# A change to a kernel

A Trainium2 kernel in Tile. Each change is traced through the code before it is run; then its result is given, and at the end why.

## The inputs

From the reference program:

~~~python
D_MODEL = 1024
BATCH = 1
SEQ = 256
DEPTH = 2
CTX_LEN = 256
GRID_W = 64
N_EVEN = (DEPTH + 1) // 2
N_ODD = DEPTH // 2
RMS_EPS = 1e-6
ADA_STD = 0.5 * D_MODEL ** -0.5
A_HEADS = 4
A_DK = 128
A_DV = 128
A_CHUNK = 64
A_WIDTH = A_HEADS * A_DV
B_GROUPS = 4
B_CH = 128
B_CHUNK = 128
B_WIDTH = B_GROUPS * B_CH
MIX_WIDTH = A_WIDTH + B_WIDTH
EVEN_IN = 3 * A_HEADS * A_DK + 2 * A_WIDTH + 2 * B_WIDTH
C_HEADS = 8
C_NOPE = 128
C_ROPE = 64
C_V = 128
C_QRANK = 384
C_KVRANK = 256
C_IN = C_QRANK + C_KVRANK + C_ROPE
Q_BLOCK = 128
ROPE_THETA = 10000.0
ATTN_SCALE = (C_NOPE + C_ROPE) ** -0.5
M_GROUPS = 4
M_PER_GROUP = 8
M_EXPERTS = M_GROUPS * M_PER_GROUP
M_TOPK = 2
M_FF = 512
M_ROWS = 256
kernel_name = 'hybrid_hgrn2_gmlp_mla_hmoe_dit'
_drawn_inputs = setup_inputs
def setup_inputs(seed: int = 0) -> dict:
    key = jax.random.key(seed)
    ks = iter(jax.random.split(key, 32))
    nrm = lambda shape, s: jax.random.normal(next(ks), shape, jnp.float32) * s
    gain = lambda shape: 1.0 + nrm(shape, 0.01)
    D = D_MODEL
    return {
        'x': nrm((BATCH, SEQ, D), 1.0),
        'c': nrm((BATCH, D), 1.0),
        'ctx': nrm((BATCH, CTX_LEN, D), 1.0),
        'c_ctx': nrm((D,), 1.0),
        'ada_w': nrm((DEPTH, D, 6 * D), ADA_STD),
        'ada_b': nrm((DEPTH, 6 * D), 0.01),
        'norm_mix_g': gain((DEPTH, D)),
        'norm_ffn_g': gain((DEPTH, D)),
        'ev_w_in': nrm((N_EVEN, D, EVEN_IN), D ** -0.5),
        'ev_lb_logits': nrm((N_EVEN + 1, A_HEADS * A_DK), 0.1),
        'ev_onorm_g': gain((N_EVEN, A_DV)),
        'ev_sgu_g': gain((N_EVEN, B_WIDTH)),
        'ev_w_s': nrm((N_EVEN, B_GROUPS, B_CHUNK, B_CHUNK), B_CHUNK ** -0.5),
        'ev_b_s': 1.0 + nrm((N_EVEN, B_GROUPS, B_CHUNK), 0.01),
        'ev_w_out': nrm((N_EVEN, MIX_WIDTH, D), MIX_WIDTH ** -0.5),
        'od_w_in': nrm((N_ODD, D, C_IN), D ** -0.5),
        'od_q_norm_g': gain((N_ODD, C_QRANK)),
        'od_w_uq': nrm((N_ODD, C_QRANK, C_HEADS * (C_NOPE + C_ROPE)), C_QRANK ** -0.5),
        'od_kv_norm_g': gain((N_ODD, C_KVRANK)),
        'od_w_ukv': nrm((N_ODD, C_KVRANK, C_HEADS * (C_NOPE + C_V)), C_KVRANK ** -0.5),
        'od_w_out': nrm((N_ODD, C_HEADS * C_V, D), (C_HEADS * C_V) ** -0.5),
        'moe_w_r1': nrm((DEPTH, D, M_GROUPS), D ** -0.5),
        'moe_b_r1': nrm((DEPTH, M_GROUPS), 0.01),
        'moe_w_r2': nrm((DEPTH, M_GROUPS, D, M_PER_GROUP), D ** -0.5),
        'moe_b_r2': nrm((DEPTH, M_GROUPS, M_PER_GROUP), 0.01),
        'moe_w_gu': nrm((DEPTH, M_EXPERTS, D, 2 * M_FF), D ** -0.5),
        'moe_w_dn': nrm((DEPTH, M_EXPERTS, M_FF, D), M_FF ** -0.5),
        'final_g': gain((D,)),
    }
def setup_inputs(seed=0):
    import zlib
    import numpy as np
    out = dict(_drawn_inputs(seed))
    spreads = {}
    factors = {'ctx': 2.858,
     'ada_b': 3.233,
     'norm_mix_g': 6.736,
     'norm_ffn_g': 5.628,
     'ev_lb_logits': 3.142,
     'ev_onorm_g': 8.0,
     'ev_sgu_g': 8.0,
     'ev_b_s': 8.0,
     'od_q_norm_g': 22.312,
     'od_kv_norm_g': 37.821,
     'moe_b_r1': 7.78,
     'moe_b_r2': 8.0,
     'final_g': 38.539}
    for name, (base, spread) in spreads.items():
        noise = np.random.default_rng([zlib.crc32(name.encode()), seed]).standard_normal(out[name].shape)
        drawn = base * np.exp(spread * noise) if base else spread * noise
        out[name] = __import__('jax').numpy.asarray(drawn.astype(out[name].dtype))
    for name, factor in factors.items():
        out[name] = (out[name] * factor).astype(out[name].dtype)
    return out
~~~

## The kernel

This version passes the check below. Parts that the changes do not touch are left out, as marked.

~~~python
from contextlib import ExitStack
import concourse.bass as bass
import concourse.tile as tile
from concourse import mybir
F32 = mybir.dt.float32
BF = mybir.dt.bfloat16
F32R = mybir.dt.float32r
I32 = mybir.dt.int32
AF = mybir.ActivationFunctionType
OP = mybir.AluOpType
AX = mybir.AxisListType
PSUM = bass.MemoryType.PSUM
DRAM = bass.MemoryType.DRAM
D = 1024
EPS = 1e-6
# ... lines 16 to 22 stand in the diff
    dbg = dbg or {}
    def open_wxa(l, n):
        wst = ExitStack()
        return wst, [wst.enter_context(tc.tile_pool(name=f"wxa{l}", bufs=n, side="right", reuse_waits="tile"))] * n
    consts = ctx.enter_context(tc.tile_pool(name="consts", bufs=1))
    wpa = ctx.enter_context(tc.tile_pool(name="wpa", bufs=2))
    wpb = ctx.enter_context(tc.tile_pool(name="wpb", bufs=2))
    dram = ctx.enter_context(tc.tile_pool(name="dram", bufs=1, space=DRAM))
    sm = ctx.enter_context(tc.tile_pool(name="sm", bufs=2))
    mm = nc.tensor.matmul
    tp = nc.tensor.transpose
    act = nc.scalar.activation
    V = nc.vector
    def dump(name, t):
        if name in dbg:
            nc.gpsimd.dma_start(dbg[name], t)
    nc.scalar.preload_act_table_set("natural_log_exp_and_others")
    xcp = ctx.enter_context(tc.tile_pool(name="xcp", bufs=1, reuse_waits="tile"))
    xx, xctx = consts.tile([128, 2, D], F32, name="xx"), xcp.tile([128, 2, D], F32, name="w")
    xs = [xx[:, 0], xx[:, 1], xctx[:, 0], xctx[:, 1]]
    for t in range(4):
        src = I["x"][0] if t < 2 else I["ctx"][0]
        nc.sync.dma_start(xs[t], src[(t % 2) * 128:(t % 2 + 1) * 128, :])
    iota = consts.tile([128, 128], F32, name="iota")
    nc.gpsimd.iota(iota, pattern=[[1, 128]], base=1, channel_multiplier=0, allow_small_or_imprecise_dtypes=True)
    ident = consts.tile([128, 128], F32, name="ident")
    nc.gpsimd.iota(ident, pattern=[[1, 128]], base=0, channel_multiplier=-1, allow_small_or_imprecise_dtypes=True)
    before = consts.tile([128, 128], BF, name="before")
    V.tensor_scalar(before, ident, 0.0, None, op0=OP.is_gt)
    V.tensor_scalar(ident, ident, 0.0, None, op0=OP.is_equal)
    ones = consts.tile([128, 128], BF, name="ones")
    V.memset(ones, 1.0)
    class Ps:
        def __init__(self, st, name, nacc, nbt, nad=0, ngu=0, ndn=0):
            self.pool = st.enter_context(tc.tile_pool(name=name, bufs=1, space=PSUM, reuse_waits="tile"))
            self.n = {"mm": nacc, "bt": nbt, "ad": nad, "gu": ngu, "dn": ndn}
        def __call__(self, tag, shape=(128, 512)):
            return self.pool.tile(list(shape), F32, name=tag, bufs=self.n[tag])
    def sigmoid_of(e, bound=True):
        if bound:
            V.tensor_scalar(e, e, 1.0e19, None, op0=OP.min)
        act(e, e, AF.Ln, bias=1.0)
        act(e, e, AF.Exp, scale=-1.0)
    def rsqrt(ss, n, inv, base=None):
        v = sm.tile([128, 8], F32, name="rs_v", bufs=4)[:, :n]
        y = sm.tile([128, 8], F32, name="rs_y", bufs=6)[:, :n]
        a = sm.tile([128, 8], F32, name="rs_a", bufs=4)[:, :n]
        if base is None:
            V.tensor_scalar(v, ss, inv, EPS, op0=OP.mult, op1=OP.add)
        else:
            V.scalar_tensor_tensor(v, ss, inv, base, op0=OP.mult, op1=OP.add)
        act(y, v, AF.Ln)
        act(y, y, AF.Exp, scale=-0.5)
        V.tensor_tensor(a, y, y, op=OP.mult)
        V.tensor_tensor(a, a, v, op=OP.mult)
        V.tensor_scalar(a, a, -0.5, 1.5, op0=OP.mult, op1=OP.add)
        V.tensor_tensor(y, y, a, op=OP.mult)
        return y
    def junk_of(n):
        return sm.tile([128, 512], BF, name="junk", bufs=1)[:, 0:n]
    def rstd_of(t, width, inv, junk=None):
        ss = sm.tile([128, 1], F32, name="ss", bufs=4)
        act(junk_of(width) if junk is None else junk, t, AF.Square, accum_out=ss)
        return rsqrt(ss, 1, inv)
    def split(src, H, L, eng=None):
        act(H, src, AF.Copy)
        (eng or V).tensor_tensor(L, src, H, op=OP.subtract)
    def mm3(out, lh, ll, rh, rl, start, stop):
        mm(out, lh, rh, start=start, stop=False, skip_group_check=True)
        mm(out, lh, rl, start=False, stop=False, skip_group_check=True)
        return mm(out, ll, rh, start=False, stop=stop, skip_group_check=True)
# ... lines 94 to 103 left out
    class Router:
        def __init__(self, l, NT, rs, cp, Q, eng=nc.gpsimd):
            self.l, self.NT, self.Q = l, NT, Q
            self.hs = [None] * NT
# ... lines 108 to 118 left out
            fill = lambda t, pattern, base, cm: nc.gpsimd.iota(t, pattern=pattern, base=base, channel_multiplier=cm,
# ... lines 120 to 124 left out
            self.cm = rs.tile([128, NT, 32], F32, name="cm")
            self.wsel = rs.tile([128, NT, 32], F32, name="wsel")
            self.nb = rs.tile([128, 32], F32, name="nb")
            self.nx = rs.tile([128, 1], I32, name="nx")
            self.Mb = rs.tile([128, NT, 32], BF, name="Mb")
            self.lg = cp.tile([128, NT, 40], F32, name="lg")
            self.v0 = cp.tile([128, NT], F32, name="v0")
        def fold(self, cp):
            C, l = self.NT // 2, self.l
# ... lines 134 to 139 left out
            for c in range(C):
# ... lines 141 to 149 left out
                self.wA.append(wA)
                self.bS.append(bS)
        def half(self, t):
            ss = sm.tile([128, 1], F32, name="ss", bufs=4)
            act(junk_of(512), xs[t][:, 0:512], AF.Square, accum_out=ss)
            V.tensor_scalar(self.v0[:, t:t + 1], ss, 1.0 / D, EPS, op0=OP.mult, op1=OP.add)
        def tile(self, t):
            cp, Q, c = self.cp, self.Q, t // 2
            ss = sm.tile([128, 1], F32, name="ss", bufs=4)
            act(junk_of(512), xs[t][:, 512:1024], AF.Square, accum_out=ss)
            rstd = rsqrt(ss, 1, 1.0 / D, self.v0[:, t:t + 1])
            xT = self.hp.tile([128, KC, 128], F32, name=self.hn, bufs=2)
            xv = xs[t].rearrange("t (p k) -> t k p", k=KC)
            for kk in range(2):
                p = Q("bt", (128, 4, 128))
                for k in range(4):
                    tp(p[:, k, :], xv[:, kk * 4 + k, :], ident)
                act(xT[:, kk * 4:kk * 4 + 4, :], p, AF.Copy)
            pl = Q("bt")
            for k in range(KC):
                mm(pl[:, 0:40], xT[:, k, :], self.wA[c][:, k, :], start=k == 0, stop=k == KC - 1)
            V.scalar_tensor_tensor(self.lg[:, t, :], pl[:, 0:40], rstd, self.bS[c], op0=OP.mult, op1=OP.add)
            return rstd
        def rows(self, t, rstd, hs, A=None, S=None):
            self.hs[t] = hs
            if A is None:
# ... lines 176 to 179 left out
                h2 = self.hp.tile([128, D], F32, name=self.hn, bufs=2)
# ... lines 181 to 183 left out
            h2 = self.cp.tile([128, D], F32, name="h2", bufs=2)
# ... lines 185 to 189 left out
        def route(self, t0, t1):
            NT, cp, Q, lg, l = t1 - t0, self.cp, self.Q, self.lg[:, t0:t1], self.l
            ts = slice(t0, t1)
            def small(shape, name, dt=F32):
                return cp.tile([128, NT] + shape, dt, name=f"{name}{t0}")
            def first_hot(x, m, name):
                q = small([5, 8], name)
                e = [128, 5 * NT, 8]
# ... lines 198 to 214 left out
            def chosen(dst, h):
                for i in range(NT):
# ... lines 217 to 220 left out
            for i in range(NT):
# ... lines 222 to 226 left out
            V.scalar_tensor_tensor(cm, prk[:, 0:NT, :], 1.0, Mb[:, ts], op0=OP.add, op1=OP.mult)
            ge = small([4], "gex")
            V.tensor_tensor(ge, lg[:, :, 0:4], m1[:, :, 0:1].to_broadcast([128, NT, 4]), op=OP.subtract)
# ... lines 230 to 240 left out
            V.tensor_tensor(w1, w1, gs.to_broadcast([128, NT, 5]), op=OP.mult)
            V.tensor_tensor(w2, w1, w2, op=OP.mult)
            for h, w in ((hb, w1), (h2, w2)):
                src = h1 if h is hb else h2
                V.tensor_tensor(h.rearrange("p t g e -> p (t g) e"), src.rearrange("p t g e -> p (t g) e"),
                                w.rearrange("p t g -> p (t g)")[:, :, None].to_broadcast([128, NT * 5, 8]), op=OP.mult)
            V.tensor_tensor(fl(hw), fl(hb), fl(h2), op=OP.add)
            chosen(self.wsel[:, ts], hw)
        def blocks(self, cp, Q):
            pc = Q("bt")
            for u in range(self.NT):
                mm(pc[:, 0:32], ones, self.Mb[:, u, :], start=u == 0, stop=u == self.NT - 1)
# ... lines 253 to 260 left out
    def load(src, pool, eng=nc.sync):
        r = []
        for i in range(src.shape[0] // 512):
            w = pool.tile([128, 4, src.shape[1]], F32, name="w")
            mark["load"] = eng.dma_start(w, src[i * 512:(i + 1) * 512, :].rearrange("(k p) n -> p k n", p=128))
            r.append(w)
        return r
    mod = dram.tile([2, 6, 2, D], F32, name="mod")
    def even_layer(HL, main):
        pst = ExitStack()
        P = Ps(pst, "ps0", 4, 3, 1)
        W_in, W_out = I["ev_w_in"][0], I["ev_w_out"][0]
        rs = main.enter_context(tc.tile_pool(name="rs0", bufs=1, reuse_waits="tile"))
        ast = ExitStack()
        ap = ast.enter_context(tc.tile_pool(name="ada", bufs=1))
        with ExitStack() as st:
# ... lines 277 to 281 left out
            for i, (src, n) in enumerate(((I["c"][0], 8), (I["c_ctx"], 8), (I["norm_mix_g"][0], 8), (I["ada_b"][0, 0:2 * D], 16))):
# ... lines 283 to 295 left out
            nc.gpsimd.iota(sbi, pattern=[[1, 24], [0, 2]], base=0, channel_multiplier=-1,
# ... lines 297 to 303 left out
            nc.gpsimd.iota(jp, pattern=[[1, 128]], base=0, channel_multiplier=-1, allow_small_or_imprecise_dtypes=True)
# ... lines 305 to 320 left out
            def ada_chunk(l, c, w, cols=None):
                g, half = divmod(c, 2)
                pa = P("ad")
                for k in range(KC):
                    for j in range(4):
                        mm(pa[32 * j:32 * j + 32, 0:128], cst[:, k, :], w[k // 4][:, k % 4, j * 128:(j + 1) * 128],
                           start=k == 0, stop=cols is not None and k == KC - 1, skip_group_check=True)
                r = ap.tile([128, 128], F32, name="ada_r", bufs=2)
                if cols is not None:
# ... lines 330 to 353 left out
            dg0 = rp.tile([128, D], BF, name="sq", bufs=1)
            for t in range(4):
                V.tensor_scalar(dg[:, t, :], ident, rstd_of(xs[t], D, 1.0 / D, dg0), None, op0=OP.mult)
# ... lines 357 to 385 left out
            def load_head(h, pool):
                r = []
                for i in range(2):
                    w = pool.tile([128, 4, 4, 128], F32, name="w")
                    for part in range(4):
                        nc.sync.dma_start(w[:, :, part, :],
                                          W_in[i * 512:(i + 1) * 512, part * 512 + h * 128:part * 512 + (h + 1) * 128]
                                          .rearrange("(k p) n -> p k n", p=128))
                    r.append(w)
# ... lines 395 to 397 left out
            def ada_ahead(pool=wpb):
                if todo:
                    l, c = todo.pop(0)
                    adaq.append((l, c, ada_load(l, c, pool)))
            def ada_next():
                ada_chunk(*adaq.pop(0))
                ada_ahead()
            def between(k, nxt, first=False):
                if k in ((4, 6) if first else (1, 4)) and adaq:
                    ada_next()
                if k == 4 and nxt is not None:
                    ahead.append(nxt())
            def proj(aH, aL, nxt, pre=None):
                w = ahead.pop(0)
                acc = [P("mm") for _ in range(4)]
                for k in range(KC):
                    if pre is not None:
                        pre(k)
                    WH = mp.tile([128, 512], F32R, name="WH", bufs=4)
                    WL = mp.tile([128, 512], F32R, name="WL", bufs=4)
# ... lines 418 to 420 left out
                    between(k, nxt, pre is not None)
# ... lines 422 to 431 left out
            with tc.issue_after(mark["load"].ins):
# ... lines 433 to 440 left out
                R = Router(0, 4, rs, ap, P, nc.sync)
# ... lines 442 to 471 left out
            def head_proj(h, nxt):
                w = ahead.pop(0)
                acc = [P("mm") for _ in range(4)]
                for k in range(KC):
                    WH = mp.tile([128, 512], F32R, name="WH", bufs=4)
                    WL = mp.tile([128, 512], F32R, name="WL", bufs=4)
# ... lines 478 to 495 left out
            def gla(h):
                qT, f, v = H.pop(h)
# ... lines 498 to 630 left out
            ahead.append(load(W_out[:, 512:1024], wxa[-1]))
# ... lines 632 to 641 left out
            w = ahead.pop(0)
            acc0 = [P("mm") for _ in range(4)]
            for k in range(KC):
                cat_split(k)
                WH = mp.tile([128, 512], F32R, name="WH", bufs=4)
                WL = mp.tile([128, 512], F32R, name="WL", bufs=4)
# ... lines 648 to 652 left out
        with ExitStack() as st:
            cp = st.enter_context(tc.tile_pool(name="out0", bufs=1, reuse_waits="tile"))
# ... lines 655 to 659 left out
                    g_ = mod[0, 2, t // 2]
                    gates[half] = cp.tile([128, 512], F32, name="gate", bufs=2)
                    nc.scalar.dma_start(gates[half], bass.AP(tensor=g_.tensor, offset=g_.offset + half * 512,
                                                            ap=[[0, 128], [1, 512]]))
                y = cp.tile([128, 512], F32, name="ymix", bufs=2)
                V.tensor_tensor(y, p, gates[half], op=OP.mult)
                (V if half else nc.gpsimd).tensor_tensor(xs[t][:, hs], xs[t][:, hs], y, op=OP.add)
            gates = {}
            R.fold(cp)
            ada_ahead(wpa)
            for t in range(4):
                residual(t, 0, acc0[t])
            rows, w, WH, WL = {}, ahead[0], [], []
            for t in range(4):
                c = t // 2
                if t % 2 == 0:
                    rows[c] = (bcast_row(cp, mod[0, 4, c], D, "rA"), bcast_row(cp, mod[0, 3, c], D, "rS"))
                acc = P("mm")
                for k in range(KC):
                    if t == 0:
                        WH.append(cp.tile([128, 512], F32R, name=f"WH{k}"))
                        WL.append(cp.tile([128, 512], F32R, name=f"WL{k}"))
                        split(w[k // 4][:, k % 4, :], WH[k], WL[k])
                    mm3(acc, tok(cH, k, t), tok(cL, k, t), WH[k], WL[k], k == 0, k == KC - 1)
                R.half(t)
                residual(t, 1, acc)
                rstd = R.tile(t)
                if t == 3:
                    R.route(0, 3)
                    R.route(3, 4)
                R.rows(t, rstd, HL.tile([128, 2, D], F32R, name=("hH0", "hL0", "hH1", "hL1")[t]), *rows[c])
            while adaq:
                ada_next()
        ast.close()
        pst.close()
        return wst, wxa, R
    def moe(R, wxa, nwb, out=None):
        l, NT, cm, wsel, nb, nx, hs = R.l, R.NT, R.cm, R.wsel, R.nb, R.nx, R.hs
        with ExitStack() as st:
            mo = st.enter_context(tc.tile_pool(name=f"moe{l}", bufs=1, reuse_waits="tile"))
            Q = Ps(st, f"psm{l}", 0, 1, 3, 2, 2)
            gate = [bcast_row(mo, mod[l, 5, c], D, f"gt{c}", eng=nc.gpsimd) for c in range(NT // 2)]
            if out is not None:
                fgr = mo.tile([8, 128], F32, name="fgr")
                nc.gpsimd.dma_start(fgr, I["final_g"].rearrange("(k p) -> k p", p=128))
            wxb = st.enter_context(tc.tile_pool(name=f"wxb{l}", bufs=nwb, reuse_waits="tile"))
            n_load = 6 * NE
            if l == 0:
                turn = [wpb] * 2 + [wpa] * 2 + wxa + [wxb] * nwb
                turn = [turn[(i - n_load) % len(turn)] for i in range(len(turn))]
            else:
                turn = [wpb] * 2 + [wpa] * 2 + wxa + [xcp] + [wxb] * nwb
            loads = []
            def load_to(n):
                for i in range(len(loads), min(n, n_load)):
                    p, j = divmod(i, 12)
                    e, j, src = (2 * p + j // 4, j % 4, I["moe_w_gu"]) if j < 8 else (2 * p + (j - 8) // 2, j % 2, I["moe_w_dn"])
                    w = turn[i % len(turn)].tile([128, 2, D], F32, name="w")
                    if i >= n_load - 4:
                        c = (i - n_load + 4) // 2
                        v = w.rearrange("p k (h n) -> p (k h) n", h=2)
                        for e in range(2):
                            nc.sync.dma_start(v[:, 2 * e:2 * e + 2],
                                              src[l, NE - 2 + e, j * 256:(j + 1) * 256, c * 512:(c + 1) * 512]
                                              .rearrange("(k p) n -> p k n", p=128))
                        loads.append(v)
# ... lines 726 to 734 stand in the diff
                return P
# ... lines 736 to 742 stand in the diff
                return Pw
            def gather(P, xT):
                n = P.shape[2]
                m = 512 // n
                for cb in range(8 // m):
                    px = Q("ad", (128, m, n))
                    for j in range(m):
                        k = cb * m + j
                        for i in range(2 * NT):
                            t, part = divmod(i, 2)
                            mm(px[:, j, :], hs[t][:, part, 128 * k:128 * k + 128], P[:, t, :],
                               start=i == 0, stop=i == 2 * NT - 1)
                    if R.mod is None:
                        if cb % 2:
                            act(xT[:, cb * m:cb * m + m], px, AF.Copy)
                        else:
                            V.tensor_copy(xT[:, cb * m:cb * m + m], px)
                        continue
                    for j in range(m):
                        k = cb * m + j
                        S, A = [R.mod[:, g, k:k + 1] for g in range(2)]
                        if j % 2:
# ... lines 765 to 778 stand in the diff
                gu = Q("gu")
                for j in range(4):
                    w_ = wg(j)
                    for k in (2 * j, 2 * j + 1):
                        w = w_[:, k % 2, :].rearrange("p (a c n) -> p c a n", a=2, c=2)
                        for c in range(2):
                            mm(gu[64 * c:64 * c + 64, :], xT[:, k, base:base + CAP], w[:, c],
# ... lines 786 to 792 stand in the diff
                sigmoid_of(e)
                V.tensor_tensor(h, h, gu[:, 256:512], op=OP.mult)
                V.tensor_tensor(h, h, e, op=OP.mult)
                return h
            def turned(h):
                ph = Q("bt", (128, 2, 2, 2, CAP))
                for par in range(2):
                    for j in range(2):
                        tp(ph[:, par, j].rearrange("p c s -> p (c s)"), h[par][:, j * 128:(j + 1) * 128], ident)
                r = []
                for par in range(2):
                    hT = mo.tile([128, 2, 2, CAP], F32, name="hT", bufs=2)
                    act(hT.rearrange("p c j s -> p j c s"), ph[:, par], AF.Copy)
                    r.append(hT)
                return r
            def gate_up_both(xT, wg):
                gus = [Q("gu") for _ in range(2)]
                for j in range(4):
                    w_ = wg(j)
                    for par in range(2):
                        for k in (2 * j, 2 * j + 1):
                            w = w_[:, k % 2, :].rearrange("p (a c n) -> p c a n", a=2, c=2)
                            for c in range(2):
                                mm(gus[par][64 * c:64 * c + 64, :], xT[:, k, CAP * par:CAP * par + CAP], w[:, c],
                                   start=k == 0, stop=k == KC - 1)
                return [hidden(gu) for gu in gus]
            def finish(hT, w, PT, ws, fg):
                py = [Q("dn") for _ in range(2)]
                z = [[Q(n) for n in ("gu", "ad")] for _ in range(2)]
# ... lines 822 to 828 stand in the diff
                        mm(z[t][c], ident, xs[t][:, cs_], start=True, stop=False, skip_group_check=c == 0)
                    for k in range(4):
                        for par in range(2):
                            mm(py[c][64 * par:64 * par + 64, :], hT[par][:, k // 2, k % 2, :],
                               w[2 * c + k // 2][:, 2 * par + k % 2, :], start=k == 0, stop=k == 3)
# ... lines 834 to 840 stand in the diff
                    for t in range(2):
                        if c:
                            mm(z[t][c], PT[:, t, :].bitcast(F32), y[c], start=False, stop=True)
                        else:
                            for part in range(2):
                                mm(z[t][c], PT[:, t, :], y0[:, part], start=False, stop=part == 1, skip_group_check=True)
                    for t in range(2):
                        ss = sm.tile([128, 1], F32, name="ss", bufs=4)
                        act(junk_of(512), z[t][c], AF.Square, accum_out=ss)
                        V.tensor_tensor(o[t][:, cs_], z[t][c], fg[:, cs_], op=OP.mult)
                        if c == 0:
                            V.tensor_scalar(v0[:, t:t + 1], ss, 1.0 / D, EPS, op0=OP.mult, op1=OP.add)
                            continue
                        rstd = rsqrt(ss, 1, 1.0 / D, v0[:, t:t + 1])
                        V.tensor_scalar(o[t], o[t], rstd, None, op0=OP.mult)
                        (nc.sync, nc.scalar)[t].dma_start(out[0, t * 128:(t + 1) * 128, :], o[t])
            def settle(hT, w, PT, ws):
                py = [Q("dn") for _ in range(2)]
                ysx = mo.tile([128, 2, 2, 512], F32, name="xT", bufs=1)
                for c in range(2):
                    ys = ysx[:, c]
                    cs_ = slice(c * 512, (c + 1) * 512)
                    for k in range(4):
                        for par in range(2):
                            mm(py[c][64 * par:64 * par + 64, :], hT[par][:, k // 2, k % 2, :],
                               w[2 * c + k // 2][:, 2 * par + k % 2, :], start=k == 0, stop=k == 3)
                    for i in range(2):
                        y = ys[:, i]
                        V.scalar_tensor_tensor(y, py[c], ws, gate[i][:, cs_], op0=OP.mult, op1=OP.mult)
                        if c:
                            for t in (2 * i, 2 * i + 1):
                                z = Q("gu")
# ... lines 873 to 879 stand in the diff
                            for part in range(2):
                                mm(cb, PT[:, t, :], y0[:, part], start=part == 0, stop=part == 1)
                            V.tensor_tensor(xs[t][:, cs_], xs[t][:, cs_], cb, op=OP.add)
            def down(hT, wd, ws):
                py = [Q("dn") for _ in range(2)]
                for j in range(2):
                    w_ = wd(j)
                    for k in (2 * j, 2 * j + 1):
                        for c in range(2):
# ... lines 889 to 905 stand in the diff
                    nc.gpsimd.tensor_tensor(xs[t][:, hs_], xs[t][:, hs_], z, op=OP.add)
            def overflow(n):
                def small(shape, name, dt=F32):
                    return mo.tile([128] + shape, dt, name=name)
                inc = small([32], "oinc0")
                V.tensor_copy(inc, nb)
                for i, sh in enumerate((1, 2, 4, 8, 16)):
                    nxt = small([32], f"oinc{(i + 1) % 2}")
                    V.tensor_copy(nxt[:, 0:sh], inc[:, 0:sh])
                    V.tensor_tensor(nxt[:, sh:32], inc[:, sh:32], inc[:, 0:32 - sh], op=OP.add)
                    inc = nxt
                sta = small([32], "osta")
                V.tensor_tensor(sta, inc, nb, op=OP.subtract)
                blk = small([1], "oblk")
                V.memset(blk, 0.0)
                with tc.For_i(0, n, 1):
                    oh, oh2 = small([32], "ooh"), small([32], "ooh2")
                    V.tensor_scalar(oh, sta, blk, None, op0=OP.is_le)
                    V.tensor_scalar(oh2, inc, blk, None, op0=OP.is_gt)
                    V.tensor_tensor(oh, oh, oh2, op=OP.mult)
                    ef, r0 = small([1], "oef"), small([1], "or0")
                    V.tensor_tensor(oh2, oh, iota[:, 0:32], op=OP.mult)
                    V.tensor_reduce(ef, oh2, axis=AX.X, op=OP.add)
                    V.tensor_scalar(ef, ef, -1.0, None, op0=OP.add)
                    ei = small([1], "oei", I32)
                    V.tensor_copy(ei, ef)
                    V.tensor_tensor(oh2, oh, sta, op=OP.mult)
                    V.tensor_reduce(r0, oh2, axis=AX.X, op=OP.add)
                    V.tensor_tensor(r0, blk, r0, op=OP.subtract)
                    V.tensor_scalar(r0, r0, 128.0, float(CAP), op0=OP.mult, op1=OP.add)
                    V.tensor_scalar(blk, blk, 1.0, None, op0=OP.add)
                    tmp = small([NT, 32], "otmp")
                    cme, we = small([NT, 1], "ocme"), small([NT, 1], "owe")
                    for src, dst in ((cm, cme), (wsel, we)):
                        V.tensor_tensor(tmp, src, oh[:, None, :].to_broadcast([128, NT, 32]), op=OP.mult)
                        V.tensor_reduce(dst[:, :, 0], tmp, axis=AX.X, op=OP.add)
                    V.tensor_scalar(cme[:, :, 0], cme[:, :, 0], r0, None, op0=OP.subtract)
                    eb = nc.values_load(ei[0:1, 0:1], engines=[mybir.EngineType.SP], min_val=0, max_val=NE - 1)
                    def chunk(src, j):
                        w = wpa.tile([128, 2, D], F32, name="w")
# ... lines 946 to 964 stand in the diff
                xT = mo.tile([128, 8, 256], F32, name="xT", bufs=1)
# ... lines 966 to 993 stand in the diff
                    finish(hT, w[8:], PT, ws, fg)
# ... lines 995 to 1006 stand in the diff
            load_to(i)
            n = nc.values_load(nx[0:1, 0:1], min_val=0, max_val=15)
            with tc.If(n > 0):
                overflow(n)
# ... lines 1011 to 1017 stand in the diff
        rs = main.enter_context(tc.tile_pool(name="rs1", bufs=1, reuse_waits="tile"))
        with ExitStack() as st:
            lp = st.enter_context(tc.tile_pool(name="mla", bufs=1, reuse_waits="tile"))
            Q = Ps(st, "psa", 4, 4)
            R = Router(1, 2, rs, lp, Q)
            W_in = I["od_w_in"][0]
            wa, wb = load(W_in[:, 0:384], wpa), load(W_in[:, 384:704], wpb)
            cs = lp.tile([128, 2, 2, 128], F32, name="cs")
            nc.gpsimd.dma_start(cs, I["rope"].rearrange("(t p) a n -> p t a n", p=128))
            rows = lp.tile([53, 128], F32, name="mrow")
            nc.gpsimd.dma_start(rows[48:51, :], I["od_q_norm_g"][0].rearrange("(k p) -> k p", p=128))
            nc.gpsimd.dma_start(rows[51:53, :], I["od_kv_norm_g"][0].rearrange("(k p) -> k p", p=128))
            nc.gpsimd.dma_start(rows[0:32, :], mod[1, 0:2].rearrange("g c (k p) -> (g c k) p", p=128))
            for g in range(2):
                nc.gpsimd.dma_start(rows[32 + 8 * g:40 + 8 * g, :], mod[1, 3 + g, 0].rearrange("(k p) -> k p", p=128))
            pm = Q("bt")
            tp(pm[:, 0:53], rows, ident[0:53, 0:53])
            gcol = lp.tile([128, 5], F32, name="gcol")
            V.tensor_copy(gcol, pm[:, 48:53])
            cols = lp.tile([128, 2, 2, KC], F32, name="mcol")
            V.tensor_copy(cols.rearrange("p g c k -> p (g c k)"), pm[:, 0:32])
            R.mod = rs.tile([128, 2, KC], F32, name="rmod")
            V.tensor_copy(R.mod.rearrange("p g k -> p (g k)"), pm[:, 32:48])
            qnT = lp.tile([128, 3, 256], F32, name="qnT")
            kvH = lp.tile([128, 2, 512], F32R, name="kvH")
            kvL = lp.tile([128, 2, 512], F32R, name="kvL")
            krH = lp.tile([128, 512], F32R, name="krH")
            krL = lp.tile([128, 512], F32R, name="krL")
            def rope(dsts, src, t, nh):
                n = 64 * nh
                fl, halves = lambda x: x.rearrange("p h n -> p (h n)"), lambda x: x.rearrange("p (q b n) -> p q b n", b=2, n=16)
                r, u = [lp.tile([128, 2, 64], F32, name=f"rope{i}", bufs=2)[:, 0:nh] for i in range(2)]
                V.tensor_tensor(fl(r), src, cs[:, t, 0, 0:n], op=OP.mult)
                for b in range(2):
                    V.tensor_tensor(halves(fl(u))[:, :, b], halves(src)[:, :, 1 - b], halves(cs[:, t, 1, 0:n])[:, :, b], op=OP.mult)
                for dst in dsts:
                    V.tensor_tensor(dst, r, u, op=OP.add)
            with tc.tile_pool(name="inp", bufs=2, reuse_waits="tile") as ip:
                def normT(p, width, t, dst, g0, low=None):
                    n = width // 128
                    q = ip.tile([128, 384], F32, name="nrm")[:, 0:width]
                    rstd = rstd_of(p, width, 1.0 / width)
                    V.tensor_scalar(q, p, rstd, None, op0=OP.mult)
                    pt = Q("bt", (128, 4, 128))
                    for k in range(n):
                        tp(pt[:, k, :], q[:, k * 128:(k + 1) * 128], ident)
                    for k in range(n):
                        d, g_ = dst[:, k, t * 128:(t + 1) * 128], gcol[:, g0 + k:g0 + k + 1]
                        if low is not None or k % 2:
                            act(d, pt[:, k, :], AF.Identity, scale=g_)
                        else:
                            V.tensor_scalar(d, pt[:, k, :], g_, None, op0=OP.mult)
                        if low is not None:
                            V.scalar_tensor_tensor(low[:, k, t * 128:(t + 1) * 128], pt[:, k, :], g_, d,
                                                   op0=OP.mult, op1=OP.subtract)
                def modulated(t):
                    c = t // 2
                    xn = ip.tile([128, D], F32, name="xn")
                    act(xn, xs[t], AF.Identity, scale=rstd_of(xs[t], D, 1.0 / D, xn))
                    hT = ip.tile([128, KC, 128], F32, name="hT")
                    for kk in range(2):
                        p = Q("bt", (128, 4, 128))
                        for j in range(4):
                            tp(p[:, j, :], xn[:, (kk * 4 + j) * 128:(kk * 4 + j + 1) * 128], ident)
                        for j in range(4):
                            k = kk * 4 + j
                            if j % 2:
                                act(hT[:, k, :], p[:, j, :], AF.Identity, scale=cols[:, 1, c, k:k + 1],
                                    bias=cols[:, 0, c, k:k + 1])
                            else:
                                V.tensor_scalar(hT[:, k, :], p[:, j, :], cols[:, 1, c, k:k + 1], cols[:, 0, c, k:k + 1],
                                                op0=OP.mult, op1=OP.add)
                    return hT
                hT_ = modulated(0)
                for t in range(4):
                    hT = hT_
                    if t < 2:
                        pq = Q("mm")
                        for k in range(KC):
                            mm(pq[:, 0:384], hT[:, k, :], wa[k // 4][:, k % 4, :], start=k == 0, stop=k == KC - 1)
                    p = Q("mm")
                    for k in range(KC):
                        mm(p[:, 0:320], hT[:, k, :], wb[k // 4][:, k % 4, :], start=k == 0, stop=k == KC - 1)
# ... lines 1101 to 1118 left out
            with tc.tile_pool(name="att", bufs=1, reuse_waits="tile") as at:
# ... lines 1120 to 1183 left out
                            P = at.tile([128, 4, 128], F32, name="P", bufs=2)
# ... lines 1185 to 1198 left out
            with tc.tile_pool(name="rt1", bufs=1, reuse_waits="tile") as R.cp, \
                    tc.tile_pool(name="out1", bufs=1, reuse_waits="tile") as cp:
                R.hp, R.hn = kp, "kn"
                gate = bcast_row(cp, mod[1, 2, 0], D, "gate", eng=nc.gpsimd)
                R.fold(cp)
                ws = [load(I["od_w_out"][0][:, half * 512:(half + 1) * 512], (wpa, wpb)[half]) for half in range(2)]
# ... lines 1205 to 1210 left out
                for k in range(KC):
                    kn = kp.tile([128, 2, 512], F32R, name="kn")
                    WH, WL = kn[:, 0], kn[:, 1]
                    split(ws[0][k // 4][:, k % 4, :], WH, WL)
# ... lines 1215 to 1221 left out
                for t in range(2):
                    tq = slice(t * 128, (t + 1) * 128)
                    acc = Q("mm")
                    for k in range(KC):
                        if t == 0:
                            WH.append(cp.tile([128, 512], F32R, name=f"WH{k}"))
                            WL.append(cp.tile([128, 512], F32R, name=f"WL{k}"))
                            split(ws[1][k // 4][:, k % 4, :], WH[k], WL[k], nc.gpsimd if k % 2 else None)
                        mm3(acc, oH[:, k, tq], oL[:, k, tq], WH[k], WL[k], k == 0, k == KC - 1)
                    residual(t, 1, acc)
                    rstds.append(R.tile(t))
                R.route(0, 2)
                for t in range(2):
                    R.rows(t, rstds[t], HL.tile([128, 2, D], F32R, name=f"s{t}"))
# ... lines 1236 to 1245 left out
    with ExitStack() as main:
        HL = main.enter_context(tc.tile_pool(name="hl1", bufs=1, side="right", reuse_waits="tile"))
        R = odd_layer(HL, main)
# ... lines 1249 to 1264 left out
def kernel(**inputs):
# ... lines 1266 to 1269 left out
    arrays, I = {}, {}
    for name in _INS + ["rope"]:
        a = rope_table() if name == "rope" else np.ascontiguousarray(inputs[name])
        arrays[f"in_{name}_dram"] = a
        I[name] = nc.dram_tensor(f"in_{name}_dram", a.shape, mybir.dt.from_np(a.dtype), kind="ExternalInput").ap()
# ... lines 1275 to 1280 left out
~~~

## The check

Each version is built for the chip and then run in the instruction-level simulator with its race detector on. The run must end, and the outputs must be finite and agree with the reference within bounds. A version can fail by a data race, a semaphore race, a deadlock, NaN or inf, wrong values, a read of memory that it has not written, or a refusal by the build. The simulator fills memory that was never written with NaN and refuses most reads of bytes that still belong to an earlier tile. Tile gives a tile its slot at its first write; tiles of one tag take their slots in the order in which the code first writes them, while other ready work may be reordered; a deadlock over slots is found when the kernel is built. The race detector takes semaphore waits and drains, with what follows from them, as order. Queue order serves between TensorE's matmuls and transposes, except in the row-tile case below; on another engine it does not order a compute instruction's write after an earlier compute instruction's read, whatever the distance. It also counts as data races, when nothing orders them, two engines on one PSUM bank and 32-partition quadrant, reads included; two matmuls from different row tiles of one tiling mode into one bank and quadrant; and two Pool instructions in which different Q7 cores both read or both write the same 16 partitions, the cores being counted from each operand's start partition. A wait on an engine's compute instruction covers its earlier compute instructions. Most reads of SBUF or PSUM bytes last written under another tensor's name are refused, padding included.

## Change 1, to the kernel above

~~~diff
--- before.py
+++ after.py
@@ -16,7 +16,7 @@
 KC = 8
 NE = 32
 CAP = 64
-MID = (4, 8)
+MID = (5, 7)
 GC = 2.0 * 0.7978845608028654 * 0.044715
 def body(ctx, tc, I, out, dbg=None, stop=None):
     nc = tc.nc
@@ -726,9 +726,9 @@
                         continue
                     nc.sync.dma_start(w, src[l, e, j * 256:(j + 1) * 256, :].rearrange("(k p) n -> p k n", p=128))
                     loads.append(w)
-            def onehots(places, io, name="P"):
+            def onehots(places, io, name="P", bufs=1):
                 a, n = places.shape[2], io.shape[1]
-                P = mo.tile([128, NT, a * n], F32R, name=name, bufs=1)
+                P = mo.tile([128, NT, a * n], F32R, name=name, bufs=bufs)
                 V.tensor_tensor(P.rearrange("p t (a n) -> p t a n", a=a),
                                 io[:, None, None, :].to_broadcast([128, NT, a, n]),
                                 places[:, :, :, None].to_broadcast([128, NT, a, n]), op=OP.is_equal)
@@ -736,7 +736,7 @@
             def weigh(P, b, weights):
                 a = weights.shape[2]
                 n = 128 // a
-                Pw = mo.tile([128, NT, 128], F32, name="Pw", bufs=1)
+                Pw = mo.tile([128, NT, 128], F32, name="z", bufs=2)
                 V.tensor_tensor(Pw.rearrange("p t (a n) -> p t a n", a=a),
                                 P[:, :, 128 * b:128 * b + 128].bitcast(F32).rearrange("p t (a n) -> p t a n", a=a),
                                 weights[:, :, :, None].to_broadcast([128, NT, a, n]), op=OP.mult)
@@ -765,14 +765,13 @@
                             act(xT[:, k], px[:, j], AF.Identity, scale=A, bias=S)
                         else:
                             V.tensor_scalar(xT[:, k], px[:, j], A, S, op0=OP.mult, op1=OP.add)
-            def back(P, b, weights):
-                Pw = weigh(P, b, weights)
+            def back(Pw):
                 pt = Q("bt", (128, 4, 128))
                 for t in range(NT):
                     tp(pt[:, t, :], Pw[:, t, :], ident)
-                ws = mo.tile([128, 1], F32, name="ws", bufs=4)
+                ws = mo.tile([128, 1], F32, name="ws", bufs=2)
                 act(junk_of(NT * 128), pt[:, 0:NT, :].rearrange("p t n -> p (t n)"), AF.Copy, accum_out=ws)
-                PT = mo.tile([128, NT, 128], F32R, name="PT", bufs=3)
+                PT = mo.tile([128, NT, 128], F32R, name="PT", bufs=2)
                 V.tensor_scalar(PT, pt[:, 0:NT, :], 0.0, None, op0=OP.is_gt)
                 return PT, ws
             def gate_up(xT, base, wg):
@@ -786,7 +785,7 @@
                                start=k == 0, stop=k == KC - 1)
                 return hidden(gu)
             def hidden(gu):
-                e = mo.tile([128, 256], F32, name="he", bufs=2)
+                e = mo.tile([128, 256], F32, name="he", bufs=1)
                 h = mo.tile([128, 256], F32, name="hh", bufs=2)
                 act(e, gu[:, 0:256], AF.Exp, scale=-1.0)
                 V.tensor_copy(h, gu[:, 0:256])
@@ -822,7 +821,7 @@
                 o_ = mo.tile([128, 2, D], F32, name="xT", bufs=1)
                 o = [o_[:, t] for t in range(2)]
                 v0 = mo.tile([128, 2], F32, name="v0")
-                y, yy = [], mo.tile([128, 2, 512], F32, name="y1")
+                y, yy = [], mo.tile([128, 2, 512], F32, name="y1", bufs=2)
                 for c in range(2):
                     cs_ = slice(c * 512, (c + 1) * 512)
                     for t in range(2):
@@ -834,7 +833,7 @@
                     y.append(yy[:, c])
                     V.scalar_tensor_tensor(y[c], py[c], ws, gate[0][:, cs_], op0=OP.mult, op1=OP.mult)
                     if c == 0:
-                        y0 = mo.tile([128, 2, 512], F32R, name="y0")
+                        y0 = mo.tile([128, 2, 512], F32R, name="y0", bufs=2)
                         split(y[0], y0[:, 0], y0[:, 1])
                 for c in range(2):
                     cs_ = slice(c * 512, (c + 1) * 512)
@@ -873,7 +872,7 @@
                                 mm(z, PT[:, t, :].bitcast(F32), y, start=True, stop=True)
                                 V.tensor_tensor(xs[t][:, cs_], xs[t][:, cs_], z, op=OP.add)
                             continue
-                        y0 = mo.tile([128, 2, 512], F32R, name=f"y{i}")
+                        y0 = mo.tile([128, 2, 512], F32R, name=f"y{i}", bufs=2)
                         split(y, y0[:, 0], y0[:, 1])
                         for t in (2 * i, 2 * i + 1):
                             cb = Q("ad")
@@ -889,17 +888,18 @@
                             for par in range(2):
                                 mm(py[c][64 * par:64 * par + 64, :], hT[par][:, k // 2, k % 2, :],
                                    w_[par][:, k % 2, c * 512:(c + 1) * 512], start=k == 0, stop=k == 3)
-                y = [mo.tile([128, 2, 512], F32R, name=f"y{c}") for c in range(2)]
+                y = [mo.tile([128, 2, 512], F32R, name=f"y{c}", bufs=2) for c in range(2)]
                 for c in range(2):
                     act(y[c][:, 0], py[c], AF.Identity, scale=ws)
                     V.scalar_tensor_tensor(y[c][:, 1], py[c], ws, y[c][:, 0], op0=OP.mult, op1=OP.subtract)
                 return y
-            def combine(y, PT, n0, n1):
-                for n in range(n0, n1):
+            def combine(pend, n0=0, n1=2 * NT):
+                for n in range(n0, n1 if pend else n0):
                     c, t = divmod(n, NT)
                     cb = Q("ad")
-                    for part in range(2):
-                        mm(cb, PT[:, t, :], y[c][:, part], start=part == 0, stop=part == 1)
+                    for i in range(2 * len(pend)):
+                        y, PT = pend[i // 2]
+                        mm(cb, PT[:, t, :], y[c][:, i % 2], start=i == 0, stop=i == 2 * len(pend) - 1)
                     hs_ = slice(c * 512, (c + 1) * 512)
                     z = mo.tile([128, 512], F32, name="z", bufs=2)
                     V.tensor_tensor(z, cb, gate[t // 2][:, hs_], op=OP.mult)
@@ -946,19 +946,17 @@
                         nc.sync.dma_start(w, src[l][bass.ds(eb, 1), j * 256:(j + 1) * 256, :]
                                           .rearrange("e (k p) n -> p (e k) n", p=128))
                         return w
-                    P = onehots(cme, iota)
-                    xT = mo.tile([128, 8, 128], F32, name="y1")
+                    P = onehots(cme, iota, "y0", 2)
+                    xT = mo.tile([128, 8, 128], F32, name="y1", bufs=2)
                     gather(P, xT)
-                    PT, ws = back(P, 0, we)
+                    PT, ws = back(weigh(P, 0, we))
                     h = gate_up_both(xT, lambda j: chunk(I["moe_w_gu"], j))
                     hT = turned(h)
                     y = down(hT, lambda j: [chunk(I["moe_w_dn"], j)] * 2, ws)
-                    combine(y, PT, 0, 2 * NT)
+                    combine([(y, PT)])
             pes = {mybir.EngineType.PE}
             NP, last = NE // 2, NE // 2 - 1
-            h, y = None, None
-            prev = None
-            backs = {}
+            pend = []
             def one_hots(g):
                 return onehots(cm[:, :, 4 * g:4 * g + 4], iota[:, 0:CAP])
             def gathered(P):
@@ -966,28 +964,28 @@
                 gather(P, xT)
                 return xT
             def step(p):
-                nonlocal xT, P, prev
+                nonlocal xT, P
                 load_to(12 * p + 12)
                 w = loads[12 * p:12 * p + 12]
                 odd = p % 2
                 b = 128 * odd
                 h = [gate_up(xT, b + CAP * par, lambda j: w[4 * par + j]) for par in range(2)]
+                Pw = weigh(P, odd, wsel[:, :, 2 * p:2 * p + 2])
+                PT, ws = back(Pw)
                 if odd and p < last:
                     P = one_hots((p + 1) // 2)
                 n = 2 * NT
-                if prev is not None:
-                    combine(*prev, 0, n - 2)
+                whole = not odd or p == last
+                if whole:
+                    combine(pend, 0, n - 2)
                 hT = turned(h)
-                if prev is not None:
-                    combine(*prev, n - 2, n)
+                if whole:
+                    combine(pend, n - 2, n)
+                    pend.clear()
                 if odd and p < last:
                     xT = gathered(P)
-                    backs[p + 1] = back(P, 0, wsel[:, :, 2 * p + 2:2 * p + 4])
-                elif not odd:
-                    backs[p + 1] = back(P, 1, wsel[:, :, 2 * p + 2:2 * p + 4])
-                PT, ws = backs.pop(p)
                 if p < last:
-                    prev = (down(hT, lambda j: (w[8 + j], w[10 + j]), ws), PT)
+                    pend.append((down(hT, lambda j: (w[8 + j], w[10 + j]), ws), PT))
                 elif out is None:
                     settle(hT, w[8:], PT, ws)
                 else:
@@ -995,12 +993,11 @@
             P = one_hots(0)
             with tc.manual_schedule(engines=pes):
                 xT = gathered(P)
-                backs[0] = back(P, 0, wsel[:, :, 0:2])
                 R.blocks(mo, Q)
                 for p in range(MID[l] + 1):
                     step(p)
-                combine(*prev, 0, 2 * NT)
-                prev = None
+                combine(pend)
+                pend.clear()
             i = len(loads)
             while turn[i % len(turn)] is not wpa:
                 i += 1
@@ -1011,7 +1008,7 @@
             with tc.manual_schedule(engines=pes):
                 for p in range(MID[l] + 1, NP):
                     if p == last and out is not None:
-                        fg = mo.tile([128, D], F32, name="P")
+                        fg = mo.tile([128, D], F32, name="y1", bufs=2)
                         spread(fg, fgr, Q, "bt")
                     step(p)
     def odd_layer(HL, main):
~~~

### Trace

1. Hunks in order.
 - `MID` goes from (4, 8) to (5, 7).
 - `onehots` gains `bufs`.
 - `weigh` moves Pw from tag "Pw" to tag "z", bufs 2.
 - `back` takes a ready Pw; "ws" goes from 4 to 2 slots and "PT" from 3 to 2.
 - "he" goes from 2 to 1.
 - `finish`, `settle` and `down` give "y0"/"y1" two slots.
 - `combine` takes a list of pairs and accumulates all of them in one "ad" bank.
 - The overflow body uses tag "y0" for P and "y1" for xT.
 - `step` weighs and turns its own P at its start, and combines only in even steps and the last one.
 - The middle flush becomes `combine(pend)`.
 - `fg` moves from tag "P" to "y1".

2. Does the pend bookkeeping give each pair exactly one combine? In step 0 `whole` is true and pend is empty, so `range(n0, n0)` does nothing; then pend=[0]. Step 1 is odd and not whole, so pend=[0,1]. Step 2 combines both, clears, and leaves [2]. For l=0 the first loop ends at p=5 with pend=[4,5], which is flushed before overflow. For l=1 it ends at p=7 with [6,7], also flushed. Step 14 leaves [14], and step 15 is whole through `p == last` and combines it. Each pair is summed once.

3. Is the accumulation right? For two pairs i runs 0..3, with start at i=0 and stop at i=3; `i % 2` selects the high or low part and `i // 2` the pair. The four matmuls are adjacent in one "ad" bank, so no other group's start falls between them. With one pair i runs 0..1, as before. The values are the sum over both pairs, and the gate multiplies the sum.

4. Is P still the right one for Pw? Step 1 weighs with b = 128*1 and experts 2..3 of P's four, and P is replaced afterwards by `one_hots(1)`. Step 2 uses b=0 of the new P. `wsel[:, :, 2 * p:2 * p + 2]` matches. In the last step P is not replaced. The indices agree.

5. Tag "z": Pw is [128, NT, 128] F32, 2048 bytes at NT=4, the same as a [128, 512] z. Pw is read by PE transposes issued directly after it, and each z by a Pool add. Neither waits on a later tile of the tag, so two slots suffice.

6. "he" with one slot: in `gate_up_both` the second `hidden` writes e after the first's multiply by e has finished. "hh" keeps two. This closes. "ws" with two slots: step p's ws is last read in step p's own `down`, so at most one is held as the next is written.

7. "y0"/"y1" with two slots: pairs 0 and 1 fill both. Step 2's `down` writes the third, and both parts of `combine(pend, ...)` stand before it on the PE. The old pair is free by then, so this closes.

8. "PT" with two slots: the same question has a different layout, because the allocation stands at the head of the step. Which tiles are live as step 2 reaches `PT, ws = back(Pw)`?
 - Step 0 wrote PT0 and put it in pend.
 - Step 1 wrote PT1 and put it in pend; no combine ran in step 1, and step 0's had an empty list.
 - PT2's write is `V.tensor_scalar(PT, pt[:, 0:NT, :], 0.0, None, op0=OP.is_gt)`. It needs PT0's slot, and PT0 is free only after its last reader.
 - At l=0, NT=4 and n=8. `combine(pend, 0, n - 2)` covers n=0..5 and `combine(pend, n - 2, n)` covers n=6 and 7. Entry 6 is c=1, t=2 and reads `PT[:, 2, :]` of PT0; entry 7 reads t=3. So the last readers of PT0 are in the second combine.

9. Can the PE get to that second combine? Between the two stands `hT = turned(h)`, whose transposes write `ph = Q("bt", ...)`. `Q = Ps(st, f"psm{l}", 0, 1, 3, 2, 2)` gives "bt" one slot. Its previous tenant is step 2's `pt`, taken in `back`. `pt` is read by the ACT copy with `accum_out=ws` and by the VectorE compare that writes PT2, so it is released only after PT2 is written.

10. The circle is then:
 - the `turned` transposes wait for pt's release;
 - pt's release waits for the compare into PT2;
 - the compare waits for PT0's slot;
 - PT0 is released by the matmuls of `combine(pend, 6, 8)`;
 - those stand behind the `turned` transposes on the PE.

11. Could the scheduler move the second combine ahead? The steps run inside `tc.manual_schedule(engines=pes)` with `pes = {mybir.EngineType.PE}`, which by its name and argument keeps the PE in written order. VectorE may be reordered, but no VectorE order helps: the missing event is a PE instruction. Moving the combine's z work ahead of the compare serves n=0..5 only. Could another slot be free? `onehots`, `weigh` and `gather` do not use "PT", and overflow's PT comes later, so exactly two slots exist, both in pend.

12. Does the cycle need particular data? No. Step 2 is traced for l=0 at build time with `MID[0] + 1` = 6 steps. The old three slots were matched to one previous, one current and one prepared tile; now there are two pending and one current, with two slots.

13. Remaining places, briefly. Overflow: P (2048 bytes) in "y0" and xT in "y1" (8*128*4 = 4096) match the slot sizes; `down` then takes the second slot of each, and pend is empty, so that closes. `fg` is 4096 bytes in "y1", and at l=1 `finish` takes the other slot for yy. Step 14's pair is combined in step 15 before that write, but `fg` is first written before step 15, while y1 of pair 14 holds one slot; pair 13's was freed in step 14, so fg fits. SBUF changes at l=0 by +8 KiB for y0/y1 and about -5 KiB for Pw, PT and he; the total cannot be formed from the printed lines. The moved `MID` changes which `turn` entry is reached at the overflow; `nwb` and the length of `wxa` are left out, so the state of the wpa pair there is open.

14. Weighing: the PT/bt circle holds on every order of the other engines, occurs at the third step of the first layer, and is a slot cycle that the build itself meets before any simulation. A lack of space or the wpa position would be only possible. The forecast is a deadlock over slots, reported while the kernel is built.

Verdict before the run: it deadlocks (chance of passing: 4 in 100).

### Result

The version deadlocked.

~~~text
DeadlockException: Deadlock detected!
Tile w_9387 (needed by I-9388, InstDMACopy from kernel.py::727) is waiting for a slot of tag 'w' (without tag= or offset=, a tile's tag is its name) of pool 'xcp' (bufs=1); all of that tag's slots are held by w_74.
Tile P_4764 (needed by I-4765, InstTensorTensor from kernel.py::732) is waiting for a slot of tag 'P' (without tag= or offset=, a tile's tag is its name) of pool 'moe0' (bufs=1); all of that tag's slots are held by P_4383.
Tile w_4694 (needed by I-4695, InstDMACopy from kernel.py::727) is waiting for a slot of tag 'w' (without tag= or offset=, a tile's tag is its name) of pool 'wxb0' (bufs=4); all of that tag's slots are held by w_4507, w_4509, w_4511, w_4513.
Tile w_4874 (needed by I-4875, InstDMACopy from kernel.py::727) is waiting for a slot of tag 'w' (without tag= or offset=, a tile's tag is its name) of pool 'wpb' (bufs=2); all of that tag's slots are held by w_4676, w_4678.
Tile w_4878 (needed by I-4879, InstDMACopy from kernel.py::727) is waiting for a slot of tag 'w' (without tag= or offset=, a tile's tag is its name) of pool 'wpa' (bufs=2); all of that tag's slots are held by w_4680, w_4682.
Tile w_4882 (needed by I-4883, InstDMACopy from kernel.py::727) is waiting for a slot of tag 'w' (without tag= or offset=, a tile's tag is its name) of pool 'wxa0' (bufs=5); all of that tag's slots are held by w_4684, w_4686, w_4688, w_4690, w_4692.
Tile PT_4577 (needed by I-4578, InstTensorScalarPtr from kernel.py::775) is waiting for a slot of tag 'PT' (without tag= or offset=, a tile's tag is its name) of pool 'moe0' (bufs=2); all of that tag's slots are held by PT_4260, PT_4381.
Tile bt_4627 (needed by I-4628, InstMatmult from kernel.py::800) is waiting for a slot of tag 'bt' (without tag= or offset=, a tile's tag is its name) of pool 'psm0' (bufs=1); all of that tag's slots are held by bt_4569.
If the tiles on a line above must be live at the same time, raise bufs= for their tag or give some of them another tag.
[cut]
~~~

## Trying a fix

Steps 8 to 10 found this circle: PT_4577 waits for PT_4260 or PT_4381, while bt_4627, the `turned` transpose, waits for bt_4569, which the PT_4577 compare reads. Finishing `combine(pend)` before `turned(h)` frees both PT tiles and takes no SBUF.

~~~diff
--- before.py
+++ after.py
@@ -975,12 +975,8 @@
                 if odd and p < last:
                     P = one_hots((p + 1) // 2)
-                n = 2 * NT
-                whole = not odd or p == last
-                if whole:
-                    combine(pend, 0, n - 2)
+                if not odd or p == last:
+                    combine(pend)
+                    pend.clear()
                 hT = turned(h)
-                if whole:
-                    combine(pend, n - 2, n)
-                    pend.clear()
                 if odd and p < last:
                     xT = gathered(P)
~~~

All readers of the two pending PT tiles now precede the transposes that need the one "bt" slot. The compare can therefore finish and release it, at NT=4 and NT=2 alike. The pairs and sums stay the same. The y0 and y1 slots are still freed before `down`. What remains is the net SBUF growth of about 3 KiB at l=0 and the layer-1 wpa position, which the deadlock may have hidden; both look likely to hold. Chance of passing: 75 in 100.

The patched version passed the check.

The run confirms the reorder: the patched version passed, though it was not run on a chip. It cures the fault, because in a step that combines `turned(h)` no longer stands before any reader of the pending `PT` tiles. It gives up the last two entries of `combine` that stood between `turned(h)` and `down`. The SBUF growth and the `wpa` position left open in the forecast passed with it; neither hunk was run alone.

## Why change 1 failed

The deciding rule, seen at work in the code and the message: a slot is freed only after the last use of its tile, for `PT` and `bt` here its last reader. Before the change, three `PT` slots served these lines, and `back` for the next step was called after `combine(*prev, n - 2, n)`, so its `pt` did not hold `bt` in front of the transposes on which that combine waited in PE order.

On a chip. The build stops while the instructions are being ordered, so no program exists and nothing reaches a chip.

The trace in hindsight. Steps 8 to 10 found the cycle, and the forecast of a deadlock at build time held. Step 13 is wrong where it says that P (2048 bytes) in "y0" and xT in "y1" "match the slot sizes": a `y0` slot is 2*512*4 = 4096 bytes, so P only fits. Step 11 took the meaning of `manual_schedule` from its name, and the message agrees with fixed PE order. Step 13 left the SBUF total and the `wpa` position open because of left-out lines; the patched version keeps those edits and passed, so the check settles both there.

To carry over. When a change keeps more results pending or cuts the slots of their tag, count the live tiles at each new write. If that write must wait for a slot, check whether the release of the slot stands behind an instruction that itself waits for a slot, of any tag, that becomes free only after that same write.
